# Modulated-norm trunk with recurrent, windowed and stick-breaking heads and output projection

A Trainium2 kernel in Tile, and a series of changes to it. Each change is traced through the code, then its result is given.

The kernel normalises and modulates `x` into split high and low parts `hh` and `hl`, then runs a chunked recurrent stage (`m_*`), a windowed attention with sinks (`a_*`) and a stick-breaking attention (`s_*`). Their gated outputs are multiplied by `w_out`. Projections are cut into small pieces by `Filler`, so that `fill(n)` puts matmuls between the steps of the attention stages. The PE runs in printed order under `tc.manual_schedule`, while pools with a fixed `bufs` per tag give out SBUF slots and PSUM banks. Deferred work is queued with `later` and issued by `tick`, which is how each stick-breaking scan in `rest` follows its scores.

## The inputs

The reference program's inputs, by name, type and shape:

~~~text
x: float32 [1, 1024, 1024]
c: float32 [1, 1024]
w_mod: float32 [1, 1024, 3072]
b_mod: float32 [1, 3072]
g_pre: float32 [1, 1024]
g_post: float32 [1, 1024]
w_in: float32 [1, 1024, 3208]
m_conv_w: float32 [1, 4, 384]
m_conv_b: float32 [1, 384]
m_wq: float32 [1, 4, 96, 96]
m_wk: float32 [1, 4, 96, 96]
m_b_i: float32 [1, 4]
m_b_f: float32 [1, 4]
m_norm_g: float32 [1, 384]
m_skip: float32 [1, 384]
a_sinks: float32 [1, 6]
w_out: float32 [1, 1024, 1024]
~~~

## The kernel

This version passes the check below. Parts that the changes do not touch are left out, as marked.

~~~python
from contextlib import ExitStack
import numpy as np
import concourse.bass as bass
import concourse.tile as tile
from concourse import mybir
from concourse._compat import with_exitstack
from concourse.masks import make_identity
F32 = mybir.dt.float32
F32R = mybir.dt.float32r
AF = mybir.ActivationFunctionType
ALU = mybir.AluOpType
AX = mybir.AxisListType
PSUM = bass.MemoryType.PSUM
P = 128
D = 1024
S = 1024
KT = 8
NT = 8
EPS = 1e-6
NEG = -1.0e30
MH, MD = 4, 96
AH = 6
SH = 4
MIF = 392
AVSV = 384
C_BSH, C_BSC, C_GPRE, C_C = 0, 8, 16, 24
C_CW, C_CB, C_NG, C_SKIP, C_SINK = 32, 44, 47, 50, 53
NCOLS = 59
WPRI, EPRI = 400, 200
GF = (40, 24, 36, 0)
PM = 12
MF = (12, 5, 5, 4)
AF_ = (4, 5, 4)
NPOOL = 3
SF = (6, 6.6, 2)
SL = 3
SGB = 8
@with_exitstack
def trunk(ctx: ExitStack, tc, x, w_ss, w_gate, rows, cols, w_mu, w_mif, w_dm, w_av, wqk, bif, alibi, w_out,
          out):
    nc = tc.nc
    V, A, G, T = nc.vector, nc.scalar, nc.gpsimd, nc.tensor
    def pool(name, bufs=1, side="left", space=None, stack=ctx):
        kw = dict(name=name, bufs=bufs, reuse_waits="tile")
        if space is not None:
            kw["space"] = space
        else:
            kw["side"] = side
        return stack.enter_context(tc.tile_pool(**kw))
    def f32(ap):
        return ap.bitcast(F32) if ap.dtype == F32R else ap
    def load(dst, src):
        nc.sync.dma_start(f32(dst), f32(src))
    store = load
    def split(dst_h, dst_l, src, e_hi, e_lo):
        e_hi(dst_h, src)
        e_lo.tensor_tensor(out=dst_l, in0=src, in1=dst_h.bitcast(F32), op=ALU.subtract)
    ctx.enter_context(tc.manual_schedule(engines={mybir.EngineType.PE}))
    cp = pool("const")
    cp.tile([P, 8], F32, name="pad")
    identr = cp.tile([P, P], F32R, name="ident")
    ident = identr.bitcast(F32)
    mkr = cp.tile([P, P], F32R, name="mkr")
    col = cp.tile([P, NCOLS], F32, name="col")
    mhalf = cp.tile([P, MH], F32, name="mhalf")
    G.memset(mhalf, -0.5)
    mzero = cp.tile([P, 1], F32, name="mzero")
    G.memset(mzero, 0.0)
    sel = cp.tile([P, 1], F32, name="sel")
# ... lines 70 to 72 left out
    csil = cp.tile([P, KT], F32, name="csil")
    gbc = cp.tile([P, D], F32, name="gbc")
    fps_stk = ExitStack()
    fps = pool("fps", bufs=2, space=PSUM, stack=fps_stk)
    def fbank(name):
        return fps.tile([P, 512], F32, tag="f", name=name)
    dram = lambda name, shape, dt=F32R: tc.dram_tile(shape, dt, name=name)
    d_qh, d_ql = dram("d_qh", [2, P, S]), dram("d_ql", [2, P, S])
    d_kh, d_kl = dram("d_kh", [2, P, S]), dram("d_kl", [2, P, S])
    d_aqh, d_aql = dram("d_aqh", [3, P, S]), dram("d_aql", [3, P, S])
    d_akh, d_akl = dram("d_akh", [1, P, S]), dram("d_akl", [1, P, S])
    d_v = dram("d_v", [NT, P, 6, P])
    d_m, d_wi = dram("d_m", [32, P], F32), dram("d_wi", [32, P], F32)
    d_ym, d_ya = dram("d_ym", [3, P, S], F32), dram("d_ya", [3, P, S], F32)
    d_yh, d_yl = dram("d_yh", [KT, P, S]), dram("d_yl", [KT, P, S])
    h_stk = ExitStack()
    hp = pool("ht", stack=h_stk)
    hh = hp.tile([P, KT, S], F32R, name="hh")
    hl = hp.tile([P, KT, S], F32R, name="hl")
    mpad_stk = ExitStack()
    mpp = pool("mpp", side="right", stack=mpad_stk)
    mup = mpp.tile([P, 3, S + 3], F32, name="mup")
# ... lines 95 to 98 left out
    xT = sp.tile([P, KT, S], F32, name="xT")
    csil32 = sp.tile([P, KT, 32], F32, name="csil32")
    id0 = sp.tile([P, P], F32, name="id0")
    make_identity(nc, id0)
    V.tensor_copy(identr, id0)
    mk = sp.tile([P, P], F32, name="mk")
# ... lines 105 to 109 left out
    ET = mybir.EngineType
    order.enter_context(tc.manual_schedule(engines={ET.DVE, ET.Activation, ET.Pool, ET.SP}))
    xt_, xs_, wmu, wmu32, mod_w, mod_t, mod_s = {}, {}, {}, {}, {}, {}, {}
    def x_load(i):
        xt_[i] = xp.tile([P, D], F32, tag="xt", bufs=8, name=f"xt{i}")
        load(xt_[i], x[i * P:(i + 1) * P, :])
    def x_sq(i):
        junk = xp.tile([P, D], F32, tag="junk", bufs=1, name=f"junk{i}")
        ss, v, r = (sp.tile([P, 1], F32, tag=z, bufs=4, name=f"{z}{i}") for z in ("ss", "var", "rstd"))
        A.activation(junk, xt_[i], AF.Square, accum_out=ss)
        xs_[i] = (ss, v, r)
    def x_var(i):
        ss, v, r = xs_[i]
        V.tensor_scalar(out=v, in0=ss, scalar1=1.0 / D, scalar2=EPS, op0=ALU.mult, op1=ALU.add)
        G.tensor_tensor(out=r, in0=v, in1=mhalf[:, 0:1], op=ALU.pow)
    def x_scale(i):
        V.tensor_scalar(out=xt_[i], in0=xt_[i], scalar1=xs_[i][2], scalar2=None, op0=ALU.mult)
    def x_turn(i):
        for g in range(2):
            ps = sps.tile([P, 512], F32, tag="b", name=f"xps{i}_{g}")
            for q in range(4):
                k = g * 4 + q
                T.transpose(ps[:, q * P:(q + 1) * P], xt_[i][:, k * P:(k + 1) * P], ident)
            dst = xT[:, g * 4:(g + 1) * 4, i * P:(i + 1) * P]
            src = ps.rearrange("p (a b) -> p a b", a=4)
            if g == 1:
                V.tensor_copy(dst, src)
            else:
                A.copy(dst, src)
    def mu_load(k):
        wmu32[k] = sp.tile([P, 384], F32, tag="wmu", bufs=4, name=f"wmu{k}")
        load(wmu32[k], w_mu[k])
    def mu_w(k):
        wh = sp.tile([P, 384], F32R, tag="wmuh", bufs=3, name=f"wmuh{k}")
        wl = sp.tile([P, 384], F32R, tag="wmul", bufs=3, name=f"wmul{k}")
        split(wh, wl, wmu32[k], A.copy, G)
        wmu[k] = (wh, wl)
    def mod_load(k):
        mod_w[k] = []
        for q in range(2):
            w = sp.tile([P, 4, 256], F32, tag="wm", bufs=7, name=f"wm{k}_{q}")
            load(w, w_ss[k][:, 4 * q:4 * q + 4, :])
            mod_w[k] += [w[:, i, :] for i in range(4)]
    def mod_rows(k):
        ps = fbank(f"mr{k}")
        for kin in range(KT):
            g = slice(32 * (kin % 4), 32 * (kin % 4) + 32)
            T.matmul(ps[g, 0:256], csil32[:, kin, :], mod_w[k][kin], start=(kin < 4), stop=(kin >= 4))
        r = sp.tile([P, 256], F32, tag="mr", bufs=2, name=f"mrow{k}")
        V.tensor_copy(r, ps[:, 0:256])
        mod_t[k] = r
    def mod_sum(k):
        ps = fbank(f"mps{k}")
        for j in range(2):
            T.matmul(ps[:, j:j + 1], mod_t[k][:, j * P:(j + 1) * P], sel, start=True, stop=True)
        sh = sp.tile([P, 1], F32, tag="sh", bufs=3, name=f"sh{k}")
        sc = sp.tile([P, 1], F32, tag="sc", bufs=3, name=f"sc{k}")
        V.tensor_scalar(out=sc, in0=ps[:, 1:2], scalar1=col[:, C_BSC + k:C_BSC + k + 1],
                        scalar2=col[:, C_GPRE + k:C_GPRE + k + 1], op0=ALU.add, op1=ALU.mult)
        V.tensor_tensor(out=sh, in0=ps[:, 0:1], in1=col[:, C_BSH + k:C_BSH + k + 1], op=ALU.add)
        mod_s[k] = (sh, sc)
    def mod_h(k, n):
        sh, sc = mod_s[k]
        t = slice(n * 512, (n + 1) * 512)
        h = sp.tile([P, 512], F32, tag="h", bufs=4, name=f"h{k}_{n}")
        V.tensor_scalar(out=h, in0=xT[:, k, t], scalar1=sc, scalar2=sh, op0=ALU.mult, op1=ALU.add)
        A.activation(hh[:, k, t], xT[:, k, t], AF.Identity, bias=sh, scale=sc)
        (V if n else G).tensor_tensor(out=hl[:, k, t], in0=h, in1=hh[:, k, t].bitcast(F32), op=ALU.subtract)
    mu_acc = [[None, None] for _ in range(3)]
    def mu_mm(k, n):
        if k == 0:
            for j in range(3):
                mu_acc[j][n] = sps.tile([P, 512], F32, tag="b" if n else "m", name=f"mu{j}_{n}")
        t = slice(n * 512, (n + 1) * 512)
        wh, wl = wmu[k]
        for w, h in ((wh, hh), (wl, hh), (wh, hl)):
            for j in range(3):
                cs = slice(j * P, (j + 1) * P)
                T.matmul(mu_acc[j][n], w[:, cs], h[:, k, t], start=(k == 0 and w is wh and h is hh),
                         stop=(k == KT - 1 and h is hl))
# ... lines 190 to 236 left out
    def prep_load(key, src, shape, tok=False):
        n = int(np.prod(shape))
        p, w, nw = (tw, "t", 4) if tok else (fw, "w", 2)
        size = 2 * MIF if tok else D
        z = p.tile([P, size], F32, tag=w + "32", bufs=2, name=f"w_{key}")
        with tc.high_priority(offset=0 if tok else WPRI):
            load(z[:, 0:n], src)
        wready[key] = (z, n, shape, p, w, nw, size)
    def prep_split(key, tok=False):
        z, n, shape, p, w, nw, size = wready[key]
        with tc.high_priority(offset=0 if tok else WPRI):
            wh = p.tile([P, size], F32R, tag=w + "hi", bufs=nw, name=f"wh_{key}")
            wl = p.tile([P, size], F32R, tag=w + "lo", bufs=nw, name=f"wl_{key}")
            A.copy(wh[:, 0:n], z[:, 0:n])
            for a, b in ((0, n // 2), (n // 2, n)):
                G.tensor_tensor(out=wl[:, a:b], in0=z[:, a:b], in1=wh.bitcast(F32)[:, a:b], op=ALU.subtract)
        wready[key] = [q[:, 0:n].rearrange("p (a b) -> p a b", a=shape[0]) for q in (wh, wl)]
    def prep(key, src, shape, tok=False):
        prep_load(key, src, shape, tok)
        prep_split(key, tok)
# ... lines 257 to 282 left out
    class ProjD:
        def __init__(self, ti, evac, pre=None, halves=(0, 1)):
            self.ti, self.evac, self.pre, self.halves = ti, evac, pre, halves
        def prep(self, stage):
            if self.halves[0] == 0:
                if stage == 0:
                    prep_load(f"d{self.ti}", w_dm[self.ti], (KT, P))
                else:
                    prep_split(f"d{self.ti}")
# ... lines 292 to 305 left out
        def __init__(self, src, N, name, evac):
            self.src, self.N, self.name, self.evac = src, N, name, evac
        def prep(self, stage):
            for b in range(4):
                if stage == 0 or f"{self.name}{b}" in wready:
                    continue
                prep(f"{self.name}{b}", self.src[b], (2, self.N), tok=True)
# ... lines 313 to 325 left out
    class Filler:
        def __init__(self, items):
            self.items, self.at, self.gen, self.m = list(items), 0, None, 0
            self.prep(0, 0)
            self.prep(0, 1)
        def prep(self, at, stage):
            if at < len(self.items):
                self.items[at].prep(stage)
        def __call__(self, n, until=99):
            while n > 0 and self.at < min(len(self.items), until):
                if self.gen is None:
                    self.prep(self.at + 1, 0)
                    self.gen, self.m = self.items[self.at].run(), 0
                    next(self.gen)
                n, self.m = n - 1, self.m + 1
                if self.m == PM:
                    self.prep(self.at + 1, 1)
                if next(self.gen, 0) == 0:
                    self.at, self.gen = self.at + 1, None
        def through(self, until):
            self(1 << 30, until)
    def evac_hl(dh, dl, j, scale, name):
        def f(ps, n, t, arg):
            h = stg.tile([P, 512], F32R, tag="sh", bufs=2, name=f"sh_{name}{j}_{n}")
            l = stg.tile([P, 512], F32R, tag="sl", bufs=2, name=f"sl_{name}{j}_{n}")
            A.activation(h, ps, AF.Copy, scale=scale)
            V.scalar_tensor_tensor(out=l, in0=ps, scalar=scale, in1=h.bitcast(F32), op0=ALU.mult,
                                   op1=ALU.subtract)
            store(dh[j, :, t], h)
            store(dl[j, :, t], l)
        return f
    def evac_v(ps, i):
        h = stg.tile([P, 512], F32R, tag="sh", bufs=2, name=f"vsh{i}")[:, 0:384]
        l = stg.tile([P, 512], F32R, tag="sl", bufs=2, name=f"vsl{i}")[:, 0:384]
        split(h, l, ps[:, 0:384], A.copy, V)
        store(d_v[i][:, :, 0:64], h.rearrange("p (h d) -> p h d", h=6))
        store(d_v[i][:, :, 64:128], l.rearrange("p (h d) -> p h d", h=6))
    m2_stk = ExitStack()
    ml2 = pool("ml2", stack=m2_stk)
    cu = ml2.tile([P, 3, S], F32, name="cu")
    ones = ml2.tile([P, P], F32, name="ones")
    V.memset(ones, 1.0)
    v97 = ml2.tile([P, NT, MH, MD + 1], F32, name="v97")
    G.memset(v97[:, :, :, MD:MD + 1], 1.0)
    igf = ml2.tile([P, 2, 32], F32, name="igf")
    def evac_mif(ps, i):
        A.copy(v97[:, i, :, 0:MD], ps[:, 0:384].rearrange("p (h d) -> p h d", h=MH))
        A.copy(igf[:, :, 4 * i:4 * i + 4], ps[:, 384:392].rearrange("p (a h) -> p a h", a=2))
    late, due, clock = ([], []), {}, [0]
    def later(n, f):
        due.setdefault(clock[0] + n, []).append(f)
    def tick():
        clock[0] += 1
        for f in due.pop(clock[0], ()):
            f()
    def from_dram(d, j):
        def src(n, t):
            z = gst.tile([P, 512], F32, tag="ymr", bufs=3, name=f"{d.name}r{j}_{n}")
            load(z, d[j, :, t])
            return z
        return src
    def gated(dst_j, name):
        def f(ps, n, t, src):
            sg = gst.tile([P, 512], F32, tag="gs", bufs=2, name=f"gs_{name}{n}")
# ... lines 390 to 392 left out
            def rest():
                if dst_j >= 6:
                    late[n].append(lambda: split(hh[:, dst_j, t], hl[:, dst_j, t], y, A.copy, V))
                    return
                h = stg.tile([P, 512], F32R, tag="sh", bufs=2, name=f"sh_{name}_{n}")
                l = stg.tile([P, 512], F32R, tag="sl", bufs=2, name=f"sl_{name}_{n}")
                split(h, l, y, A.copy, G)
                store(d_yh[dst_j, :, t], h)
                store(d_yl[dst_j, :, t], l)
            later(1, lambda: G.tensor_tensor(out=y, in0=y, in1=sg, op=ALU.mult))
            later(2, rest)
        return f
    fill = Filler([ProjT(w_mif, MIF, "mif", evac_mif), ProjD(7, evac_hl(d_akh, d_akl, 0, 1.0, "ak")),
                   ProjT(w_av, AVSV, "av", evac_v)]
                  + [ProjD(4 + j, evac_hl(d_aqh, d_aql, j, 0.125, "aq")) for j in range(3)]
                  + [z for j in range(2) for z in (ProjD(j, evac_hl(d_qh, d_ql, j, 0.125, "sq")),
                                                   ProjD(2 + j, evac_hl(d_kh, d_kl, j, 1.0, "sk")))]
                  + [ProjD(8 + j, gated(j, f"mz{j}"), from_dram(d_ym, j)) for j in range(3)]
                  + [ProjD(11 + j, gated(3 + j, f"az{j}"), from_dram(d_ya, j)) for j in range(3)]
                  + [ProjD(14 + j, gated(6 + j, f"sz{j}"), lambda n, t, j=j: ys[:, j, t], halves=hs)
                     for j, hs in ((0, (0, 1)), (1, (0,)), (1, (1,)))])
    I_AV, I_AQ, I_SQ, I_MZ, I_SZ, I_SZ1 = 2, 3, 6, 10, 16, 18
    I_SZ0 = 17
    sstk.close()
    fill(1)
    cvp_stk = ExitStack()
    cvp = pool("cvp", stack=cvp_stk)
    for j in range(3):
        V.tensor_scalar(out=cu[:, j, :], in0=mup[:, j, 0:S], scalar1=col[:, C_CW + 4 * j:C_CW + 4 * j + 1],
                        scalar2=col[:, C_CB + j:C_CB + j + 1], op0=ALU.mult, op1=ALU.add)
        for tap in range(1, 4):
            V.scalar_tensor_tensor(out=cu[:, j, :], in0=mup[:, j, tap:tap + S],
                                   scalar=col[:, C_CW + 4 * j + tap:C_CW + 4 * j + tap + 1], in1=cu[:, j, :],
                                   op0=ALU.mult, op1=ALU.add)
        sg = cvp.tile([P, S], F32, tag="sg", bufs=3, name=f"cusg{j}")
        A.activation(sg, cu[:, j, :], AF.Sigmoid)
        G.tensor_tensor(out=cu[:, j, :], in0=cu[:, j, :], in1=sg, op=ALU.mult)
    cvp_stk.close()
    fill.through(1)
    mps_stk = ExitStack()
    mps = pool("mps", bufs=1, space=PSUM, stack=mps_stk)
    def trbank(name):
        return mps.tile([P, 512], F32, tag="tr", bufs=2, name=name)
    gstk = ExitStack()
    gp_ = pool("gp", side="right", stack=gstk)
    def gate_row():
        gacc = gp_.tile([P, D], F32, name="gacc")
        rowb = gp_.tile([P, 2, D], F32, name="rowb")
        load(rowb, rows.partition_broadcast(P))
        for k in range(KT):
            w = gw.tile([P, D], F32, tag="wg", bufs=4, name=f"wg{k}")
            load(w, w_gate[k])
            c = csil[:, k:k + 1]
            if k == 0:
                V.tensor_scalar(out=gacc, in0=w, scalar1=c, scalar2=None, op0=ALU.mult)
            else:
                V.scalar_tensor_tensor(out=gacc, in0=w, scalar=c, in1=gacc, op0=ALU.mult, op1=ALU.add)
        return gacc, rowb
    def gate_sum():
        A.activation(rowb[:, 1, :], rowb[:, 1, :], AF.Copy, scale=float(D) ** 0.5)
        for n in range(2):
            cs = slice(n * 512, (n + 1) * 512)
            ps = trbank(f"gbps{n}")
            T.matmul(ps, ones, gacc[:, cs], start=True, stop=True)
            V.tensor_tensor(out=gbc[:, cs], in0=ps, in1=rowb[:, 0, cs], op=ALU.add)
            G.tensor_tensor(out=gbc[:, cs], in0=gbc[:, cs], in1=rowb[:, 1, cs], op=ALU.mult)
    gm = ml2.tile([MD, MH, MD], F32, name="gm")
    bi = ml2.tile([32, 2], F32, name="bi")
# ... lines 461 to 463 left out
    Q = lambda name, sh=(32, P): mgp.tile(list(sh), F32, name=name)
# ... lines 465 to 518 left out
    carry = ml2.tile([MD, 32], F32, name="carry")
# ... lines 520 to 523 left out
    tcol = ml2.tile([P, 96], F32, name="tcol")
# ... lines 525 to 527 left out
    CUP = [(0, 0, 0, 96), (1, 0, 96, 32), (1, 1, 0, 64), (2, 1, 64, 64), (2, 2, 0, 32), (3, 2, 32, 96)]
# ... lines 529 to 531 left out
    def m_load(c):
        p = mw if c else ml2
        if c % 2 == 0:
            z = p.tile([MD, MH, 2 * P], F32, tag="cuh", bufs=2 if c else 1, name=f"cuh{c}")
            at = [0] * MH
            for h, j, p0, n in CUP:
                load(z[at[h]:at[h] + n, h, :], cu[p0:p0 + n, j, c * P:(c + 2) * P])
                at[h] += n
            cuh[c], cuh[c + 1] = z[:, :, 0:P], z[:, :, P:2 * P]
        c4 = slice(4 * c, 4 * c + 4)
        mbc = p.tile([P, MH, P], F32, tag="mbc", bufs=2 if c else 1, name=f"mbc{c}")
        load(mbc, d_m[c4, :].partition_broadcast(P))
        wib = None
        if c > 0:
            wib = mw.tile([MD, MH, P], F32, tag="wib", name=f"wib{c}")
            load(wib, d_wi[c4, :].partition_broadcast(MD))
        e_ = p.tile([P, MH, P], F32, tag="e", bufs=2 if c else 1, name=f"e{c}")
        V.tensor_tensor(out=e_, in0=acol[:, c4].unsqueeze(2).to_broadcast([P, MH, P]), in1=mbc, op=ALU.subtract)
        G.affine_select(out=e_, in_=e_, pattern=[[0, MH], [1, P]], base=0, channel_multiplier=-1,
                        compare_op=ALU.is_ge, fill=NEG)
        A.activation(e_, e_, AF.Exp)
        st[c] = dict(wib=wib, e=e_)
    m_load(0)
    gw_stk = ExitStack()
    gw = pool("gw", stack=gw_stk)
    gacc, rowb = gate_row()
    fill(GF[3])
    fill.through(I_AQ)
    gate_sum()
    gw_stk.close()
# ... lines 562 to 566 left out
    bias_a = al0.tile([P, AH, 2 * P], F32, name="bias_a")
    load(bias_a, alibi)
    mw_stk = ExitStack()
    mo = pool("mo", bufs=2, stack=mw_stk)
    mw = pool("mw", bufs=2, stack=mw_stk)
    def m_qk(c):
        d, kc = st[c], cuh[c]
        qps = trbank(f"qps{c}")
        for h in range(MH):
            T.matmul(qps[0:MD, h * P:(h + 1) * P], gm[:, h, :], kc[:, h, :], start=True, stop=True)
        d["q1"] = mw.tile([MD, MH, P], F32, tag="q1", name=f"q1_{c}")
        with tc.high_priority(offset=WPRI + 50):
            A.copy(d["q1"], heads(qps[0:MD, :], MH))
        if c > 0:
            d["q2"] = mw.tile([MD, MH, P], F32, tag="q2", name=f"q2_{c}")
            V.tensor_tensor(out=d["q2"], in0=heads(qps[0:MD, :], MH), in1=d["wib"], op=ALU.mult)
        if c < NT - 1:
            kps = trbank(f"kps{c}")
            for j in range(3):
                T.transpose(kps[:, j * P:(j + 1) * P], cu[:, j, c * P:(c + 1) * P], ident)
            d["ku"] = mw.tile([P, MH, MD], F32, tag="ku", name=f"ku{c}")
            V.tensor_tensor(out=d["ku"], in0=heads(kps[:, 0:384], MH),
                            in1=wscol[:, 4 * c:4 * c + 4].unsqueeze(2).to_broadcast([P, MH, MD]), op=ALU.mult)
    def m_sc(c):
        d, kc = st[c], cuh[c]
        ps = mps.tile([P, 512], F32, tag="s", name=f"sps{c}")
        for h in range(MH):
            T.matmul(ps[:, h * P:(h + 1) * P], kc[:, h, :], d["q1"][:, h, :], start=True, stop=True)
        d["am"] = mw.tile([P, MH, P], F32, tag="am", name=f"am{c}")
        V.tensor_tensor(out=d["am"], in0=heads(ps, MH), in1=d["e"], op=ALU.mult)
        if c < NT - 1:
            cps = mps.tile([P, 512], F32, tag="c", name=f"cps{c}")
            for h in range(MH):
                T.matmul(cps[0:MD, h * E1:(h + 1) * E1], d["ku"][:, h, :], v97[:, c, h, :], start=True, stop=True)
            cv = heads(cps[0:MD, 0:MH * E1], MH)
            cn = mw.tile([MD, MH, E1], F32, tag="cn", name=f"cn{c}")
            if c == 0:
# ... lines 604 to 609 left out
    def m_num(c):
        d = st[c]
        nps = mps.tile([P, 512], F32, tag="n", name=f"nps{c}")
# ... lines 613 to 618 left out
        num = mo.tile([P, MH, E1], F32, tag="num", name=f"num{c}")
# ... lines 620 to 622 left out
        sm = mo.tile([P, 3, MH], F32, tag="sm", name=f"sm{c}")
# ... lines 624 to 633 left out
        d["hn"] = mo.tile([P, MH, MD], F32, tag="hn", name=f"hn{c}")
        V.tensor_tensor(out=d["hn"], in0=num[:, :, 0:MD], in1=r_.unsqueeze(2).to_broadcast([P, MH, MD]),
                        op=ALU.mult)
    def m_y(c):
# ... lines 638 to 640 left out
        yps = mps.tile([P, 512], F32, tag="y", name=f"yps{c}")
        for j in range(3):
            T.transpose(yps[:, j * P:(j + 1) * P], hf[:, j * P:(j + 1) * P], ident)
        ym = cu[:, :, tt]
        G.tensor_tensor(out=ym, in0=ym, in1=col[:, C_SKIP:C_SKIP + 3].unsqueeze(2).to_broadcast([P, 3, P]),
                        op=ALU.mult)
        for j in range(3):
            V.scalar_tensor_tensor(out=ym[:, j, :], in0=yps[:, j * P:(j + 1) * P],
                                   scalar=col[:, C_NG + j:C_NG + j + 1], in1=ym[:, j, :], op0=ALU.mult,
                                   op1=ALU.add)
        store(d_ym[:, :, tt].rearrange("j p t -> p j t"), ym)
    heads_of = lambda d: d.rearrange("j (q r) t -> r (j q) t", r=64)
    at_, pr_ = {}, {}
    def a_load(i):
        t2 = slice(i * P, (i + 2) * P)
        kb = max(0, i - 1)
        kr, nr = slice(kb * P, (i + 2) * P), i + 2 - kb
        p = al0 if i % 4 == 0 else al1
        ka = p.tile([P, 2, 2, 3 * P], F32R, tag="ka", bufs=1, name=f"ka{i}")
        qa = p.tile([P, AH, 2 * P], F32R, tag="qa", bufs=1, name=f"qa{i}")
        va = p.tile([P, 3, 2, P], F32R, tag="va", bufs=1, name=f"va{i}")
        load(qa[0:64], heads_of(d_aqh)[:, :, t2])
        load(qa[64:128], heads_of(d_aql)[:, :, t2])
        for n, d in enumerate((d_akh, d_akl)):
            for q in range(2):
                load(ka[q * 64:(q + 1) * 64, :, n, 0:nr * P], heads_of(d)[:, :, kr])
        load(va[:, 0:nr], d_v[kb:i + 2, :, 0:2, :].rearrange("b p h d -> p b h d"))
        for q in range(2):
            k0 = max(0, i + q - 1)
            at_[i + q] = dict(q=qa[:, :, q * P:(q + 1) * P], nb=i + q + 1 - k0, kb=k0 - kb, ka=ka, va=va)
    fill.through(I_AQ + 1)
    for c in range(NT):
        m_qk(c)
        if c + 1 < NT:
            m_load(c + 1)
        fill(MF[1], I_MZ)
        m_sc(c)
        fill(MF[2], I_MZ)
        if c == NT - 2:
            fill.through(I_SQ)
            a_load(0)
        m_num(c)
        if c > 0:
            m_y(c - 1)
        fill(MF[3], I_MZ)
    fill(MF[0], I_MZ)
    m_y(NT - 1)
    mw_stk.close()
# ... lines 689 to 693 left out
    al1 = pool("al1", side="right", stack=al_stk)
    ap_ = pool("ap", stack=astk)
    bstk = ExitStack()
    bps = pool("bps", bufs=1, space=PSUM, stack=bstk)
    turn_ = {}
    def bank(kind, banks, name):
        n = turn_[kind] = turn_.get(kind, -1) + 1
        return bps.tile([P, 512], F32, tag=f"b{banks[n % len(banks)]}", name=name)
    sink = col[:, C_SINK:C_SINK + AH]
    def a_z(i, h2):
        d = at_[i]
        nk = d["nb"] * P
        if h2 == 0:
            d["zb"] = ap_.tile([P, AH, 2 * P], F32, tag="zb", bufs=3, name=f"zb{i}")
            d["mx"] = ap_.tile([P, 4 * AH], F32, tag="mx", bufs=3, name=f"mx{i}")
# ... lines 709 to 719 left out
    def a_stat(i):
        d = at_[i]
        return [d["mx"][:, q * AH:(q + 1) * AH] for q in range(4)]
    def a_max(i):
        m_, nm, sm, es = a_stat(i)
        V.tensor_tensor(out=m_, in0=m_, in1=sink, op=ALU.max)
        V.tensor_scalar(out=nm, in0=m_, scalar1=-1.0, scalar2=None, op0=ALU.mult)
        V.tensor_tensor(out=es, in0=sink, in1=m_, op=ALU.subtract)
    def a_exp(i, hs):
        m_, nm, sm, es = a_stat(i)
        d = at_[i]
        nk = d["nb"] * P
        if 0 in hs:
            A.activation(es, es, AF.Exp)
        for h in hs:
            z = d["zb"][:, h, 0:nk]
            A.activation(z, z, AF.Exp, bias=nm[:, h:h + 1], accum_out=sm[:, h:h + 1])
    def a_norm(i):
        m_, nm, sm, es = a_stat(i)
        d = at_[i]
        nk = d["nb"] * P
        V.tensor_tensor(out=sm, in0=sm, in1=es, op=ALU.add)
        V.reciprocal(out=sm, in_=sm)
        for h in (0, 3, 1, 4, 2, 5):
            z = d["zb"][:, h, 0:nk]
            (G if h >= 6 - NPOOL else V).tensor_scalar(out=z, in0=z, scalar1=sm[:, h:h + 1], scalar2=None, op0=ALU.mult)
    def a_t(i, kv, b):
        if b >= at_[i]["nb"]:
            return
        tp = bank("tp", (2, 3), f"atp{i}_{kv}_{b}")[:, 0:3 * P].rearrange("p (a b) -> p a b", a=3)
        for q in range(3):
            T.transpose(tp[:, q, :], at_[i]["zb"][:, kv * 3 + q, b * P:(b + 1) * P], ident)
        ph = ap_.tile([P, 3, P], F32R, tag="ph", bufs=4, name=f"ph{i}_{kv}_{b}")
        pl = ap_.tile([P, 3, P], F32R, tag="pl", bufs=4, name=f"pl{i}_{kv}_{b}")
        split(ph, pl, tp, A.copy, V)
        pr_[i, kv, b] = (ph, pl)
    def a_pv(i, kv, b):
        d = at_[i]
        if b >= d["nb"]:
            return
        if b == 0:
            d["o", kv] = bank("ao", (4, 5), f"ao{i}_{kv}")[:, 0:3 * P].rearrange("p (a b) -> p a b", a=3)
        if kv == 0 and b == 0:
            d["ya"] = ap_.tile([64, AH, P], F32, tag="ya", bufs=2, name=f"ya{i}")
        ph, pl = pr_.pop((i, kv, b))
        ops, vt = d["o", kv], d["va"][:, d["kb"] + b, kv, :]
        T.matmul(ops, vt, ph, start=(b == 0), stop=False)
        T.matmul(ops, vt, pl, start=False, stop=(b == d["nb"] - 1))
        if b < d["nb"] - 1:
            return
        ya = d["ya"]
        tmp = ap_.tile([64, 3, P], F32, tag="atmp", bufs=2, name=f"atmp{i}_{kv}")
        A.copy(tmp, ops[64:128])
        V.tensor_tensor(out=ya[:, 3 * kv:3 * kv + 3, :], in0=ops[0:64], in1=tmp, op=ALU.add)
        if kv == 1:
            store(heads_of(d_ya)[:, :, i * P:(i + 1) * P], ya)
    def s_load(h):
        p = kpa if h % 2 == 0 else kp
        qs = p.tile([P, S], F32R, tag="qs", bufs=1, name=f"qs{h}")
        kh = p.tile([P, S], F32R, tag="kh", bufs=1, name=f"kh{h}")
        kl = p.tile([P, S], F32R, tag="kl", bufs=1, name=f"kl{h}")
        vh = p.tile([P, NT, P], F32R, tag="vh", bufs=1, name=f"vh{h}")
        j, p0 = h // 2, (h % 2) * 64
        for z, a, b in ((qs, d_qh, d_ql), (kh, d_kh, d_kh), (kl, d_kl, d_kl)):
            load(z[0:64], a[j, p0:p0 + 64, :])
            load(z[64:128], b[j, p0:p0 + 64, :])
        load(vh, d_v[:, :, 2 + h, :].rearrange("b p d -> p b d"))
        sh_[h] = (qs, kh, kl, vh)
    sh_, attn, op_t = {}, {}, {}
    lag = []
    for i in range(2):
        for h2 in range(3):
            a_z(i, h2)
            fill(AF_[0], I_MZ)
            if i == 1:
                a_exp(0, (2 * h2, 2 * h2 + 1))
        a_max(i)
    a_norm(0)
    for i in range(NT):
        if i % 2 == 0 and i + 2 < NT:
            a_load(i + 2)
        if i == NT - 2:
            fill.through(I_SQ + 2)
            s_load(0)
        nb = at_[i]["nb"]
        for n in range(4):
            if n < 3 and i + 2 < NT:
                a_z(i + 2, n)
            fill(AF_[1] if i < NT - 1 else AF_[1] + 3, I_MZ if i < NT - 1 else I_SZ)
            if i == NT - 1:
                tick()
            if n % 2 < nb:
                a_t(i, n // 2, n % 2)
                lag.append((i, n // 2, n % 2))
            if n < 2 and i + 1 < NT:
                a_exp(i + 1, range(3 * n, 3 * n + 3))
            if n == 2 and i + 1 < NT:
                a_norm(i + 1)
            if len(lag) > 3:
                a_pv(*lag.pop(0))
            if n == 2 and i + 2 < NT:
                a_max(i + 2)
    for step in lag:
        fill(AF_[2], I_SZ)
        tick()
        a_pv(*step)
    astk.close()
    al_stk.close()
    g_stk = ExitStack()
    ysp = pool("ysp", side="right", stack=g_stk)
    ys = ysp.tile([P, 2, S], F32, name="ys")
    kstk = ExitStack()
    kp = pool("kp", side="right", stack=kstk)
    def s_z(h, i, lo, nxt):
        qs, kh, kl, _ = sh_[h]
        w = min(512, (i + 1) * P - lo)
        zps = bank("z", (0, 1, 4), f"z{h}_{i}_{lo}")
        qt = qs[:, i * P:(i + 1) * P]
        T.matmul(zps[:, 0:w], qt, kh[:, lo:lo + w], start=True, stop=False)
        T.matmul(zps[:, 0:w], qt, kl[:, lo:lo + w], start=False, stop=nxt is not None)
        if nxt is None:
            T.matmul(zps[:, w - P:w], identr, mkr, start=False, stop=True)
        sg = kp.tile([P, 512], F32, tag="sg", bufs=SGB, name=f"sg{h}_{i}_{lo}")
        pr = kp.tile([P, 513], F32, tag="pr", bufs=4, name=f"pr{h}_{i}_{lo}")
        A.activation(sg[:, 0:w], zps[:, 0:w], AF.Sigmoid)
        A.activation(zps[:, 0:w], zps[:, 0:w], AF.Sigmoid, scale=-1.0)
        attn[h, i, lo // 512] = sg
        if nxt is None:
            V.memset(pr[:, w:w + 1], 1.0)
        else:
            V.tensor_copy(pr[:, w:w + 1], nxt)
        def rest():
            rev = lambda z: z[:, 0:w][:, ::-1]
            V.tensor_tensor_scan(out=rev(pr), data0=rev(zps), data1=mzero[:, 0:1].to_broadcast([P, w]),
                                 initial=1.0 if nxt is None else nxt, op0=ALU.mult, op1=ALU.add)
            (G if w > 256 and (h > 0 or i > 3) else V).tensor_tensor(out=sg[:, 0:w], in0=sg[:, 0:w], in1=pr[:, 1:w + 1], op=ALU.mult)
        later(1, rest)
        return pr[:, 0:1]
    def s_t(h, pair, g):
        tp = bank("tp", (2, 3), f"tp{h}_{pair}_{g}").rearrange("p (a b) -> p a b", a=2)
        last = g == pair
        for bb in range(2):
            b = 2 * g + bb
            for ti in range(2):
                i = 2 * pair + ti
                if b <= i:
                    T.transpose(tp[:, bb, ti * P:(ti + 1) * P],
                                attn[h, i, b // 4][:, (b % 4) * P:(b % 4 + 1) * P], ident)
        ah = kp.tile([P, 2, 256], F32R, tag="ah", bufs=SL + 1, name=f"ah{h}_{pair}_{g}")
        al = kp.tile([P, 2, 256], F32R, tag="al", bufs=SL + 1, name=f"al{h}_{pair}_{g}")
        for sl in (((slice(None), 0), (slice(None), 1, slice(P, 256))) if last else ((slice(None),),)):
            split(ah[sl], al[sl], tp[sl], A.copy, V)
        op_t[h, pair, g] = (ah, al)
    def s_pv(h, pair, g):
        quad, vh = pair // 2, sh_[h][3]
        if pair % 2 == 0 and g == pair:
            op_t[h, quad] = bank(f"o{quad}", (5 if h < SH - 1 or quad == 0 else 4,), f"ops{h}_{quad}")
        ops = op_t[h, quad]
        ah, al = op_t.pop((h, pair, g))
        for bb in range(2):
            b = 2 * g + bb
            c0 = P if (g == pair and bb == 1) else 0
            o = ops[:, (pair % 2) * 256 + c0:(pair % 2) * 256 + 256]
            T.matmul(o, vh[:, b, :], ah[:, bb, c0:256], start=(b == 2 * pair), stop=False)
            T.matmul(o, vh[:, b, :], al[:, bb, c0:256], start=False, stop=(b == 1))
        if pair % 2 == 1 and g == 0:
            p0 = (h % 2) * 64
            t = slice(quad * 512, (quad + 1) * 512)
            tmp = kp.tile([P, 512], F32, tag="otmp", bufs=1, name=f"otmp{h}_{quad}")
            A.copy(tmp[p0:p0 + 64, :], ops[64:128, :])
            V.tensor_tensor(out=ys[p0:p0 + 64, h // 2, t], in0=ops[0:64, :], in1=tmp[p0:p0 + 64, :], op=ALU.add)
    steps = [(h, pair, g) for h in range(SH) for pair in range(4) for g in range(pair, -1, -1)]
    pieces = [(h, i, lo) for h in range(SH) for pair in range(4) for lo in range(pair // 2 * 512, -1, -512)
              for i in (2 * pair, 2 * pair + 1)]
    uses = {p: [s for s, (h, pair, g) in enumerate(steps) if h == p[0] and pair == p[1] // 2 and g // 2 == p[2] // 512]
            for p in pieces}
    nxt, done = {}, 0
    def z_piece():
        nonlocal done
        h, i, lo = pieces[done]
        if h not in sh_:
            s_load(h)
        nxt[h, i] = s_z(h, i, lo, nxt.get((h, i)))
        done += 1
    for _ in range(4):
        z_piece()
        fill(SF[0], I_SZ)
        tick()
    lag, total = [], 0.0
    for s, step in enumerate(steps):
        if step[1] == 1 and step[2] == 1 and step[0] + 1 < SH:
            s_load(step[0] + 1)
        assert all(done > n for n, p in enumerate(pieces) if uses[p][0] <= s)
        s_t(*step)
        lag.append(step)
        for _ in range(SF[2]):
            if done < len(pieces) and (done < SGB or uses[pieces[done - SGB]][-1] <= s):
                z_piece()
        total += SF[1]
        fill(int(total), I_SZ if step[0] < SH - 1 else I_SZ0)
        total -= int(total)
        if len(lag) > SL:
            s_pv(*lag.pop(0))
        tick()
    for step in lag:
        fill(4, I_SZ0)
        s_pv(*step)
        tick()
    for _ in range(3):
        tick()
# ... lines 930 to 933 left out
    woh = wop.tile([P, KT, D], F32R, name="woh")
    wol = wop.tile([P, KT, D], F32R, name="wol")
    def wo_load(k):
        w = wop.tile([P, D], F32, tag="wo", bufs=2, name=f"wo{k}")
        load(w, w_out[k])
        split(woh[:, k, :], wol[:, k, :], w, A.copy, V if k % 2 else G)
    def y_load(n):
        t = slice(n * 512, (n + 1) * 512)
        for _ in range(3):
            tick()
        for z in late[n]:
            z()
        for k in range(6):
            load(hh[:, k, t], d_yh[k, :, t])
            load(hl[:, k, t], d_yl[k, :, t])
    for k in range(4):
        wo_load(k)
    fill.through(I_SZ1)
    y_load(0)
    for k in range(4, KT):
        wo_load(k)
    fill.through(99)
    y_load(1)
    fw_stk.close()
# ... lines 958 to 961 left out
    def out_mm(i, n, k):
        t, cs = slice(i * P, (i + 1) * P), slice(n * 512, (n + 1) * 512)
        if k == 0:
            pso[i, n] = fbank(f"op{i}_{n}") if i % 4 == 3 else ops_.tile([P, 512], F32, tag="op", name=f"op{i}_{n}")
        o = pso[i, n]
        T.matmul(o, hh[:, k, t], woh[:, k, cs], start=(k == 0), stop=False)
        T.matmul(o, hl[:, k, t], woh[:, k, cs], start=False, stop=False)
        T.matmul(o, hh[:, k, t], wol[:, k, cs], start=False, stop=(k == KT - 1))
    def out_fin(i):
        t = slice(i * P, (i + 1) * P)
        xr = op_.tile([P, D], F32, tag="xr", bufs=2, name=f"xr{i}")
        load(xr, x[t, :])
        st = op_.tile([P, 4], F32, tag="st", bufs=2, name=f"st{i}")
        ot = op_.tile([P, D], F32, tag="ot", bufs=2, name=f"ot{i}")
        for n in range(2):
            cs = slice(n * 512, (n + 1) * 512)
            sj = op_.tile([P, 512], F32, tag="sj", bufs=2, name=f"sj{i}_{n}")
# ... lines 979 to 1001 left out
def lay_out(inputs):
# ... lines 1003 to 1022 left out
    bif = np.stack([np.tile(f["m_b_i"][0], NT), np.tile(f["m_b_f"][0], NT)], axis=1)
# ... lines 1024 to 1030 left out
def kernel(**inputs):
# ... lines 1032 to 1035 left out
    for name, a in lay_out(inputs).items():
        a = np.ascontiguousarray(a)
        arrays[f"in_{name}_dram"] = a
        args.append(nc.dram_tensor(f"in_{name}_dram", a.shape, mybir.dt.from_np(a.dtype), kind="ExternalInput").ap())
    args.append(nc.dram_tensor("out_0_dram", (S, D), F32, kind="ExternalOutput").ap())
# ... lines 1041 to 1045 left out
~~~

## The check

Each version is built for the chip and then run in the instruction-level simulator with its race detector on. The run must end, and the outputs must be finite and agree with the reference within bounds. A version can fail by a data race (a PSUM bank conflict among them), a semaphore race, a deadlock, NaN or inf, wrong values, a read of memory that it has not written, or a refusal by the build. The simulator fills memory that was never written with NaN and refuses most reads of bytes that still belong to an earlier tile. Tile gives a tile its slot at its first write; tiles of one tag take their slots in the order in which the code first writes them, while other ready work may be reordered; a deadlock over slots is found when the kernel is built.

## Change 1, to the kernel above

~~~diff
--- before.py
+++ after.py
@@ -780,9 +780,14 @@
         kl = p.tile([P, S], F32R, tag="kl", bufs=1, name=f"kl{h}")
         vh = p.tile([P, NT, P], F32R, tag="vh", bufs=1, name=f"vh{h}")
         j, p0 = h // 2, (h % 2) * 64
-        for z, a, b in ((qs, d_qh, d_ql), (kh, d_kh, d_kh), (kl, d_kl, d_kl)):
-            load(z[0:64], a[j, p0:p0 + 64, :])
-            load(z[64:128], b[j, p0:p0 + 64, :])
+        odd = lambda z, o: z.rearrange("p (a b c) -> p a b c", b=2, c=P)[:, :, o, :]
+        for o in range(2):
+            for n, d in enumerate((d_qh, d_ql)):
+                q0 = 64 * (n ^ o)
+                load(odd(qs[q0:q0 + 64, :], o), odd(d[j, p0:p0 + 64, :], o))
+        for z, d in ((kh, d_kh), (kl, d_kl)):
+            for q0 in (0, 64):
+                load(z[q0:q0 + 64], d[j, p0:p0 + 64, :])
         load(vh, d_v[:, :, 2 + h, :].rearrange("b p d -> p b d"))
         sh_[h] = (qs, kh, kl, vh)
     sh_, attn, op_t = {}, {}, {}
@@ -830,15 +835,23 @@
     ys = ysp.tile([P, 2, S], F32, name="ys")
     kstk = ExitStack()
     kp = pool("kp", side="right", stack=kstk)
-    def s_z(h, i, lo, nxt):
+    def s_mm(h, i, lo):
         qs, kh, kl, _ = sh_[h]
+        zs = []
+        for n in range(2):
+            w = min(512, (i + n + 1) * P - lo)
+            zs.append((bank("z", (0, 1, 4), f"z{h}_{i + n}_{lo}"), w, qs[:, (i + n) * P:(i + n + 1) * P],
+                       lo + 512 >= (i + n + 1) * P))
+        for zps, w, qt, diag in zs:
+            T.matmul(zps[:, 0:w], qt, kh[:, lo:lo + w], start=True, stop=False)
+            if diag:
+                T.matmul(zps[:, w - P:w], identr, mkr, start=False, stop=False)
+        for n, (zps, w, qt, diag) in enumerate(zs):
+            r = slice(64 * n, 64 * n + 64)
+            T.matmul(zps[:, 0:w], qt[r], kl[r, lo:lo + w], start=False, stop=True)
+        return [z[0] for z in zs]
+    def s_z(h, i, lo, nxt, zps):
         w = min(512, (i + 1) * P - lo)
-        zps = bank("z", (0, 1, 4), f"z{h}_{i}_{lo}")
-        qt = qs[:, i * P:(i + 1) * P]
-        T.matmul(zps[:, 0:w], qt, kh[:, lo:lo + w], start=True, stop=False)
-        T.matmul(zps[:, 0:w], qt, kl[:, lo:lo + w], start=False, stop=nxt is not None)
-        if nxt is None:
-            T.matmul(zps[:, w - P:w], identr, mkr, start=False, stop=True)
         sg = kp.tile([P, 512], F32, tag="sg", bufs=SGB, name=f"sg{h}_{i}_{lo}")
         pr = kp.tile([P, 513], F32, tag="pr", bufs=4, name=f"pr{h}_{i}_{lo}")
         A.activation(sg[:, 0:w], zps[:, 0:w], AF.Sigmoid)
@@ -899,11 +912,12 @@
         h, i, lo = pieces[done]
         if h not in sh_:
             s_load(h)
-        nxt[h, i] = s_z(h, i, lo, nxt.get((h, i)))
-        done += 1
-    for _ in range(4):
+        for n, zps in enumerate(s_mm(h, i, lo)):
+            nxt[h, i + n] = s_z(h, i + n, lo, nxt.get((h, i + n)), zps)
+        done += 2
+    for _ in range(2):
         z_piece()
-        fill(SF[0], I_SZ)
+        fill(2 * SF[0], I_SZ)
         tick()
     lag, total = [], 0.0
     for s, step in enumerate(steps):
@@ -912,8 +926,8 @@
         assert all(done > n for n, p in enumerate(pieces) if uses[p][0] <= s)
         s_t(*step)
         lag.append(step)
-        for _ in range(SF[2]):
-            if done < len(pieces) and (done < SGB or uses[pieces[done - SGB]][-1] <= s):
+        for _ in range(SF[2] // 2):
+            if done < len(pieces) and (done < SGB or uses[pieces[done + 1 - SGB]][-1] <= s):
                 z_piece()
         total += SF[1]
         fill(int(total), I_SZ if step[0] < SH - 1 else I_SZ0)
~~~

The change stores `qs` with its halves swapped for odd query blocks, issues the score matmuls of two blocks together in `s_mm`, and multiplies `kl` by one 64-row half of `qs`. Two things are to be checked: whether rows `r` of `qs` hold the `d_qh` half for each block, and whether both banks that `s_mm` takes from `(0, 1, 4)` have had their earlier readers issued.

`odd(z, o)` picks the 128-column blocks of parity `o`. `q0 = 64 * (n ^ o)` puts `d_qh` in rows 0–63 for even blocks and rows 64–127 for odd ones, with `d_ql` in the other half. Every pair of pieces starts at an even `i`, so `n` in `s_mm` is the block's parity and `r` selects the `d_qh` rows. `kh` and `kl` repeat their 64 rows, so the 128-row product with `kh` ignores the swap. Only the low-times-low term is dropped, a term that `mu_mm` omits too.

`bank` deals 0, 1, then 4, 0, then 1, 4, so the two tiles of a call never share a bank. Each tile's last reader is the scan in `rest`. `SF[2] // 2` is 1, so a `tick()` separates any two `z_piece` calls and issues both scans, which also write `pr[:, 0:1]` before the next piece reads it. Bank 4 passes to `ops` for `h = 3` only in step 36; the 48 pieces end in step 32.

Verdict: it passes the check.

Result: the version passed the check.

## Change 2, on top of change 1

~~~diff
--- before.py
+++ after.py
@@ -926,8 +926,8 @@
         assert all(done > n for n, p in enumerate(pieces) if uses[p][0] <= s)
         s_t(*step)
         lag.append(step)
-        for _ in range(SF[2] // 2):
-            if done < len(pieces) and (done < SGB or uses[pieces[done + 1 - SGB]][-1] <= s):
+        for _ in range(SF[2]):
+            if done < len(pieces) and (done < SGB or uses[pieces[done - SGB]][-1] <= s):
                 z_piece()
         total += SF[1]
         fill(int(total), I_SZ if step[0] < SH - 1 else I_SZ0)
~~~

The change lets each step call `z_piece` up to `SF[2]` times instead of `SF[2] // 2`, and tests `uses` at `done - SGB`. Two things are to be checked: whether the scan in `rest` that writes `pr[:, 0:1]` is issued before a later `s_z` reads that column as `nxt`, and whether every bank of `(0, 1, 4)` has its last reader issued before `s_mm` takes it again.

`SF[2]` is 2, and `tick()` runs once, at the end of a step. The version it starts from leaves `done` at 4 before the loop. In step 0 the test `done < SGB` admits both calls (4 < 8, 6 < 8): first pieces `(0, 4, 512)` and `(0, 5, 512)`, then `(0, 4, 0)` and `(0, 5, 0)`.

For `(0, 4, 512)`, `w` is 128 and only `V.memset(pr[:, w:w + 1], 1.0)` has written its `pr`, in column 128. Its scan waits in `later(1, rest)` for the tick. Piece `(0, 4, 0)` then issues `V.tensor_copy(pr[:, w:w + 1], nxt)`, which reads column 0 ahead of that scan. `pr` has four slots and the tile of `(0, 4, 512)` is the fifth, so column 0 still belongs to piece `(0, 0, 0)`. The read is refused; a chip would take a stale value.

The eighth bank taken is bank 1, whose scan for `(0, 4, 512)` is also unissued. That scan needs no later matmul, so the bank is merely waited for.

Verdict: it reads memory that it has not written, or goes out of bounds.

Result: the version read memory that it had not written, or went out of bounds.

~~~text
RuntimeError: Attempt to read data for sbuf tensor pr0_4_512_3570 (id: 508) accessed memory that's potentially conflicting with
  - pr0_0_0_3472 (line 856, id: 491)
~~~

## Change 3, to the kernel above

~~~diff
--- before.py
+++ after.py
@@ -424,7 +424,7 @@
             V.scalar_tensor_tensor(out=cu[:, j, :], in0=mup[:, j, tap:tap + S],
                                    scalar=col[:, C_CW + 4 * j + tap:C_CW + 4 * j + tap + 1], in1=cu[:, j, :],
                                    op0=ALU.mult, op1=ALU.add)
-        sg = cvp.tile([P, S], F32, tag="sg", bufs=3, name=f"cusg{j}")
+        sg = cvp.tile([P, S], F32, tag="sg", bufs=2, name=f"cusg{j}")
         A.activation(sg, cu[:, j, :], AF.Sigmoid)
         G.tensor_tensor(out=cu[:, j, :], in0=cu[:, j, :], in1=sg, op=ALU.mult)
     cvp_stk.close()
@@ -886,8 +886,9 @@
             p0 = (h % 2) * 64
             t = slice(quad * 512, (quad + 1) * 512)
             tmp = kp.tile([P, 512], F32, tag="otmp", bufs=1, name=f"otmp{h}_{quad}")
-            A.copy(tmp[p0:p0 + 64, :], ops[64:128, :])
-            V.tensor_tensor(out=ys[p0:p0 + 64, h // 2, t], in0=ops[0:64, :], in1=tmp[p0:p0 + 64, :], op=ALU.add)
+            with tc.high_priority(offset=EPRI):
+                A.copy(tmp[p0:p0 + 64, :], ops[64:128, :])
+                V.tensor_tensor(out=ys[p0:p0 + 64, h // 2, t], in0=ops[0:64, :], in1=tmp[p0:p0 + 64, :], op=ALU.add)
     steps = [(h, pair, g) for h in range(SH) for pair in range(4) for g in range(pair, -1, -1)]
     pieces = [(h, i, lo) for h in range(SH) for pair in range(4) for lo in range(pair // 2 * 512, -1, -512)
               for i in (2 * pair, 2 * pair + 1)]
~~~

The change gives the `sg` tiles of the convolution stage two slots instead of three and raises the priority of the copy and add that evacuate `ops` in `s_pv`. Two things are to be checked: whether the third `cusg` tile gets its slot only after the multiply has read the first, and whether the raised pair keeps its order around the single `otmp` slot and the `ops` bank.

The convolution loop makes three `cusg` tiles. Each is written by `A.activation(sg, cu[:, j, :], AF.Sigmoid)` and read only by the `G.tensor_tensor` that follows. With two slots, the tile for `j = 2` needs one at its sigmoid, and the slot of `j = 0` is released when that tile's multiply is done. That multiply needs only the taps and sigmoid of `j = 0`, all earlier in the code, so the wait always ends.

`tc.high_priority(offset=EPRI)` changes which ready instruction is picked, not what makes it ready. `A.copy` still depends on the matmuls into `ops`, which the PE issues in printed order, and the add still depends on `tmp` and `ops`. `otmp` has one slot: the next quad's copy must wait for this add, and tiles of one tag are first written in code order. The next `ops` tile on `b5` waits for both readers, which depend on nothing behind it. Every quad carries the same offset, and each writes its own part of `ys`.

Verdict: it passes the check.

Result: the version passed the check.

## Change 4, to the kernel above

~~~diff
--- before.py
+++ after.py
@@ -57,7 +57,6 @@
         e_lo.tensor_tensor(out=dst_l, in0=src, in1=dst_h.bitcast(F32), op=ALU.subtract)
     ctx.enter_context(tc.manual_schedule(engines={mybir.EngineType.PE}))
     cp = pool("const")
-    cp.tile([P, 8], F32, name="pad")
     identr = cp.tile([P, P], F32R, name="ident")
     ident = identr.bitcast(F32)
     mkr = cp.tile([P, P], F32R, name="mkr")
@@ -424,7 +423,7 @@
             V.scalar_tensor_tensor(out=cu[:, j, :], in0=mup[:, j, tap:tap + S],
                                    scalar=col[:, C_CW + 4 * j + tap:C_CW + 4 * j + tap + 1], in1=cu[:, j, :],
                                    op0=ALU.mult, op1=ALU.add)
-        sg = cvp.tile([P, S], F32, tag="sg", bufs=3, name=f"cusg{j}")
+        sg = cvp.tile([P, S], F32, tag="sg", bufs=2, name=f"cusg{j}")
         A.activation(sg, cu[:, j, :], AF.Sigmoid)
         G.tensor_tensor(out=cu[:, j, :], in0=cu[:, j, :], in1=sg, op=ALU.mult)
     cvp_stk.close()
@@ -569,6 +568,31 @@
     mw_stk = ExitStack()
     mo = pool("mo", bufs=2, stack=mw_stk)
     mw = pool("mw", bufs=2, stack=mw_stk)
+    CUP = [(0, 0, 0, 96), (1, 0, 96, 32), (1, 1, 0, 64), (2, 1, 64, 64), (2, 2, 0, 32), (3, 2, 32, 96)]
+    E1 = MD + 1
+    heads = lambda z, n: z.rearrange("p (h d) -> p h d", h=n)
+    cuh, st, cstate = {}, {}, {}
+    def m_load(c):
+        if c % 2 == 0:
+            z = mw.tile([MD, MH, 2 * P], F32, tag="cuh", name=f"cuh{c}")
+            at = [0] * MH
+            for h, j, p0, n in CUP:
+                load(z[at[h]:at[h] + n, h, :], cu[p0:p0 + n, j, c * P:(c + 2) * P])
+                at[h] += n
+            cuh[c], cuh[c + 1] = z[:, :, 0:P], z[:, :, P:2 * P]
+        c4 = slice(4 * c, 4 * c + 4)
+        mbc = mw.tile([P, MH, P], F32, tag="mbc", name=f"mbc{c}")
+        load(mbc, d_m[c4, :].partition_broadcast(P))
+        wib = None
+        if c > 0:
+            wib = mw.tile([MD, MH, P], F32, tag="wib", name=f"wib{c}")
+            load(wib, d_wi[c4, :].partition_broadcast(MD))
+        e_ = mw.tile([P, MH, P], F32, tag="e", name=f"e{c}")
+        V.tensor_tensor(out=e_, in0=acol[:, c4].unsqueeze(2).to_broadcast([P, MH, P]), in1=mbc, op=ALU.subtract)
+        G.affine_select(out=e_, in_=e_, pattern=[[0, MH], [1, P]], base=0, channel_multiplier=-1,
+                        compare_op=ALU.is_ge, fill=NEG)
+        A.activation(e_, e_, AF.Exp)
+        st[c] = dict(wib=wib, e=e_)
     def m_qk(c):
         d, kc = st[c], cuh[c]
         qps = trbank(f"qps{c}")
@@ -668,6 +692,7 @@
         for q in range(2):
             k0 = max(0, i + q - 1)
             at_[i + q] = dict(q=qa[:, :, q * P:(q + 1) * P], nb=i + q + 1 - k0, kb=k0 - kb, ka=ka, va=va)
+    m_load(0)
     fill.through(I_AQ + 1)
     for c in range(NT):
         m_qk(c)
@@ -760,7 +785,7 @@
         if b == 0:
             d["o", kv] = bank("ao", (4, 5), f"ao{i}_{kv}")[:, 0:3 * P].rearrange("p (a b) -> p a b", a=3)
         if kv == 0 and b == 0:
-            d["ya"] = ap_.tile([64, AH, P], F32, tag="ya", bufs=2, name=f"ya{i}")
+            d["ya"] = ap_.tile([P, 3, P], F32, tag="ya", bufs=2, name=f"ya{i}")
         ph, pl = pr_.pop((i, kv, b))
         ops, vt = d["o", kv], d["va"][:, d["kb"] + b, kv, :]
         T.matmul(ops, vt, ph, start=(b == 0), stop=False)
@@ -768,11 +793,17 @@
         if b < d["nb"] - 1:
             return
         ya = d["ya"]
-        tmp = ap_.tile([64, 3, P], F32, tag="atmp", bufs=2, name=f"atmp{i}_{kv}")
-        A.copy(tmp, ops[64:128])
-        V.tensor_tensor(out=ya[:, 3 * kv:3 * kv + 3, :], in0=ops[0:64], in1=tmp, op=ALU.add)
+        tmp = ap_.tile([P, 3, P], F32, tag="atmp", bufs=2, name=f"atmp{i}_{kv}")
+        for par in range(2):
+            hs = [q for q in range(3) if (kv * 3 + q) % 2 == par]
+            qs_ = slice(hs[0], hs[-1] + 1, 2)
+            j0 = (kv * 3 + hs[0]) // 2
+            js = slice(j0, j0 + len(hs))
+            pp = slice(par * 64, par * 64 + 64)
+            A.copy(tmp[pp, js, :], ops[64:128, qs_, :])
+            V.tensor_tensor(out=ya[pp, js, :], in0=ops[0:64, qs_, :], in1=tmp[pp, js, :], op=ALU.add)
         if kv == 1:
-            store(heads_of(d_ya)[:, :, i * P:(i + 1) * P], ya)
+            store(d_ya[:, :, i * P:(i + 1) * P].rearrange("j p t -> p j t"), ya)
     def s_load(h):
         p = kpa if h % 2 == 0 else kp
         qs = p.tile([P, S], F32R, tag="qs", bufs=1, name=f"qs{h}")
~~~

The change drops `pad`, gives `cusg` two slots, redefines `m_load` on `mw` with a second `m_load(0)`, and builds `ya` on 128 partitions. Two things are to be checked: whether the second `m_load(0)` reads unmodified `cu` and fits the two slots of each `mw` tag, and whether `pp`, `js` and `qs_` put all six heads where `d_ya` expects them.

In the printed lines `cu` is last written before the loop by the convolution's multiply; its only later writer there, `m_y`, is first called at `c = 1`. The second `m_load(0)` stands before the loop, so it reads the same `cu` as the first. It fills the new `cuh` and `st` that `m_qk` and `m_sc` look up. `e` for chunk 2 is requested after `m_qk(1)`, when `m_sc(0)` and `m_num(0)`, the users of chunk 0's `e`, already stand before it. `cuh` for chunk 4 comes after `m_qk(3)`, with `m_sc(1)` behind it. Two slots suffice. `pad` was never accessed, and the third `cusg` needs only the first one's multiply.

For `kv = 0`, heads 0 and 2 go to rows 0–63 at `js` 0:2, and head 1 to rows 64–127 at 0:1. For `kv = 1`, head 4 goes to rows 0–63 at 2:3, and heads 3 and 5 to rows 64–127 at 1:3. Head 2j + `par` thus sits at block j, row half `par`, which is the layout `heads_of` gives `d_ya`. All six places are written before the store, and every operand spans 64 partitions.

Verdict: it passes the check.

Result: the version passed the check.

## Change 5, to the kernel above

~~~diff
--- before.py
+++ after.py
@@ -870,18 +870,31 @@
         for sl in (((slice(None), 0), (slice(None), 1, slice(P, 256))) if last else ((slice(None),),)):
             split(ah[sl], al[sl], tp[sl], A.copy, V)
         op_t[h, pair, g] = (ah, al)
-    def s_pv(h, pair, g):
+    def s_pv(*two):
+        for st in two:
+            s_ph(*st)
+        for st in two:
+            s_pl(*st)
+    def s_ph(h, pair, g):
         quad, vh = pair // 2, sh_[h][3]
         if pair % 2 == 0 and g == pair:
             op_t[h, quad] = bank(f"o{quad}", (5 if h < SH - 1 or quad == 0 else 4,), f"ops{h}_{quad}")
+        ops = op_t[h, quad]
+        ah, al = op_t[h, pair, g]
+        for bb in range(2):
+            b = 2 * g + bb
+            c0 = P if (g == pair and bb == 1) else 0
+            o = ops[:, (pair % 2) * 256 + c0:(pair % 2) * 256 + 256]
+            T.matmul(o, vh[:, b, :], ah[:, bb, c0:256], start=(b == 2 * pair), stop=False)
+    def s_pl(h, pair, g):
+        quad, vh = pair // 2, sh_[h][3]
         ops = op_t[h, quad]
         ah, al = op_t.pop((h, pair, g))
         for bb in range(2):
             b = 2 * g + bb
             c0 = P if (g == pair and bb == 1) else 0
-            o = ops[:, (pair % 2) * 256 + c0:(pair % 2) * 256 + 256]
-            T.matmul(o, vh[:, b, :], ah[:, bb, c0:256], start=(b == 2 * pair), stop=False)
-            T.matmul(o, vh[:, b, :], al[:, bb, c0:256], start=False, stop=(b == 1))
+            o = ops[64 * bb:64 * bb + 64, (pair % 2) * 256 + c0:(pair % 2) * 256 + 256]
+            T.matmul(o, vh[:, b, 0:64], al[:, bb, c0:256], start=False, stop=(g == 0))
         if pair % 2 == 1 and g == 0:
             p0 = (h % 2) * 64
             t = slice(quad * 512, (quad + 1) * 512)
@@ -918,12 +931,12 @@
         total += SF[1]
         fill(int(total), I_SZ if step[0] < SH - 1 else I_SZ0)
         total -= int(total)
-        if len(lag) > SL:
-            s_pv(*lag.pop(0))
+        if len(lag) > SL + 1:
+            s_pv(lag.pop(0), lag.pop(0))
         tick()
-    for step in lag:
+    while lag:
         fill(4, I_SZ0)
-        s_pv(*step)
+        s_pv(*(lag.pop(0) for _ in range(min(2, len(lag)))))
         tick()
     for _ in range(3):
         tick()
~~~

The change splits `s_pv` into `s_ph` and `s_pl`, runs them over two steps at a time, and sends the `al` products to alternating 64-row halves of `ops`. Two things are to be checked: whether the first step's `ops` is finished before `s_ph` of the second takes the same bank, and whether `start=True` in `s_ph` leaves set the written-bits that a pending `s_pl` needs.

`steps` begins `(0, 0, 0)`, `(0, 1, 1)`, `(0, 1, 0)`, `(0, 2, 2)`. `len(lag) > SL + 1` first holds in step 4 and next in step 6, so the second call pairs `(0, 1, 0)` with `(0, 2, 2)`. Both quads of `h = 0` use tag `b5`, and `bps` has `bufs=1`. `s_ph(0, 2, 2)` opens quad 1's tile, and its first matmul needs that bank. Quad 0 holds it until its last `al` matmuls, the copy to `tmp` and the add to `ys`, all inside `s_pl(0, 1, 0)`, which comes after both `s_ph`. The PE keeps printed order, so the matmul waits for matmuls behind it. Step 6's `al` waits as well: the four slots belong to steps 2 to 5.

In the first call, `s_ph(0, 1, 1)` uses `start=True` in pair 0's bank. The Trainium skill's "PSUM — Partial Sum Buffer" says this clears the bits of the whole bank in the written quadrants, so the pending `s_pl(0, 0, 0)` would overwrite. The slot circle stops the build first.

Verdict: it deadlocks.

Result: the version deadlocked.

~~~text
DeadlockException: Deadlock detected!
Tile vh2_4014 (needed by I-4021, InstDMACopy from kernel.py::53) is waiting for a slot of tag 'vh' of pool 'kpa' (bufs=1); all of that tag's slots are held by vh0_3223.
Tile qs3_4411 (needed by I-4415, InstDMACopy from kernel.py::53) is waiting for a slot of tag 'qs' of pool 'kp' (bufs=1); all of that tag's slots are held by qs1_3594.
Tile kh3_4412 (needed by I-4417, InstDMACopy from kernel.py::53) is waiting for a slot of tag 'kh' of pool 'kp' (bufs=1); all of that tag's slots are held by kh1_3595.
Tile kl3_4413 (needed by I-4419, InstDMACopy from kernel.py::53) is waiting for a slot of tag 'kl' of pool 'kp' (bufs=1); all of that tag's slots are held by kl1_3596.
[cut]
~~~

## Change 6, to the kernel above

~~~diff
--- before.py
+++ after.py
@@ -780,9 +780,14 @@
         kl = p.tile([P, S], F32R, tag="kl", bufs=1, name=f"kl{h}")
         vh = p.tile([P, NT, P], F32R, tag="vh", bufs=1, name=f"vh{h}")
         j, p0 = h // 2, (h % 2) * 64
-        for z, a, b in ((qs, d_qh, d_ql), (kh, d_kh, d_kh), (kl, d_kl, d_kl)):
-            load(z[0:64], a[j, p0:p0 + 64, :])
-            load(z[64:128], b[j, p0:p0 + 64, :])
+        odd = lambda z, o: z.rearrange("p (a b c) -> p a b c", b=2, c=P)[:, :, o, :]
+        for o in range(2):
+            for n, d in enumerate((d_qh, d_ql)):
+                q0 = 64 * (n ^ o)
+                load(odd(qs[q0:q0 + 64, :], o), odd(d[j, p0:p0 + 64, :], o))
+        for z, d in ((kh, d_kh), (kl, d_kl)):
+            for q0 in (0, 64):
+                load(z[q0:q0 + 64], d[j, p0:p0 + 64, :])
         load(vh, d_v[:, :, 2 + h, :].rearrange("b p d -> p b d"))
         sh_[h] = (qs, kh, kl, vh)
     sh_, attn, op_t = {}, {}, {}
@@ -865,23 +870,36 @@
                 if b <= i:
                     T.transpose(tp[:, bb, ti * P:(ti + 1) * P],
                                 attn[h, i, b // 4][:, (b % 4) * P:(b % 4 + 1) * P], ident)
-        ah = kp.tile([P, 2, 256], F32R, tag="ah", bufs=SL + 1, name=f"ah{h}_{pair}_{g}")
-        al = kp.tile([P, 2, 256], F32R, tag="al", bufs=SL + 1, name=f"al{h}_{pair}_{g}")
+        ah = kp.tile([P, 2, 256], F32R, tag="ah", bufs=SL + 2, name=f"ah{h}_{pair}_{g}")
+        al = kp.tile([P, 2, 256], F32R, tag="al", bufs=SL + 2, name=f"al{h}_{pair}_{g}")
         for sl in (((slice(None), 0), (slice(None), 1, slice(P, 256))) if last else ((slice(None),),)):
             split(ah[sl], al[sl], tp[sl], A.copy, V)
         op_t[h, pair, g] = (ah, al)
-    def s_pv(h, pair, g):
+    def s_pv(*two):
+        for st in two:
+            s_ph(*st)
+        for st in two:
+            s_pl(*st)
+    def s_ph(h, pair, g):
         quad, vh = pair // 2, sh_[h][3]
         if pair % 2 == 0 and g == pair:
             op_t[h, quad] = bank(f"o{quad}", (5 if h < SH - 1 or quad == 0 else 4,), f"ops{h}_{quad}")
+        ops = op_t[h, quad]
+        ah, al = op_t[h, pair, g]
+        for bb in range(2):
+            b = 2 * g + bb
+            c0 = P if (g == pair and bb == 1) else 0
+            o = ops[:, (pair % 2) * 256 + c0:(pair % 2) * 256 + 256]
+            T.matmul(o, vh[:, b, :], ah[:, bb, c0:256], start=(b == 2 * pair), stop=False)
+    def s_pl(h, pair, g):
+        quad, vh = pair // 2, sh_[h][3]
         ops = op_t[h, quad]
         ah, al = op_t.pop((h, pair, g))
         for bb in range(2):
             b = 2 * g + bb
             c0 = P if (g == pair and bb == 1) else 0
-            o = ops[:, (pair % 2) * 256 + c0:(pair % 2) * 256 + 256]
-            T.matmul(o, vh[:, b, :], ah[:, bb, c0:256], start=(b == 2 * pair), stop=False)
-            T.matmul(o, vh[:, b, :], al[:, bb, c0:256], start=False, stop=(b == 1))
+            o = ops[64 * bb:64 * bb + 64, (pair % 2) * 256 + c0:(pair % 2) * 256 + 256]
+            T.matmul(o, vh[:, b, 0:64], al[:, bb, c0:256], start=False, stop=(g == 0))
         if pair % 2 == 1 and g == 0:
             p0 = (h % 2) * 64
             t = slice(quad * 512, (quad + 1) * 512)
@@ -918,12 +936,12 @@
         total += SF[1]
         fill(int(total), I_SZ if step[0] < SH - 1 else I_SZ0)
         total -= int(total)
-        if len(lag) > SL:
-            s_pv(*lag.pop(0))
+        if len(lag) > SL + 1:
+            s_pv(lag.pop(0), lag.pop(0))
         tick()
-    for step in lag:
+    while lag:
         fill(4, I_SZ0)
-        s_pv(*step)
+        s_pv(*(lag.pop(0) for _ in range(min(2, len(lag)))))
         tick()
     for _ in range(3):
         tick()
~~~

The change swaps the `qs` halves for odd blocks, gives `ah` and `al` `SL + 2` slots, and runs `s_pv` as `s_ph` then `s_pl` over two steps. Two things are to be checked: whether the unchanged `s_z` forms the same products from the swapped `qs`, and whether `s_ph` of the second step leaves the first step's `ops` bank and written-bits intact until its `s_pl` and evacuation.

`s_z` multiplies all 128 rows of `qt` by `kh` and then by `kl`, and both of those hold the same 64 rows in each half. Exchanging the `d_qh` and `d_ql` halves for odd blocks only permutes the contraction, so the products are the same.

`s_pv` runs when `lag` reaches five: in step 4 on steps 0 and 1, in step 6 on steps 2 and 3, `(0, 1, 0)` and `(0, 2, 2)`. Five `ah` and `al` slots cover that. The bank does not: `s_ph(0, 2, 2)` asks `b5`, with `bufs=1`, for quad 1 while quad 0's tile holds it. Quad 0 ends with the `al` matmuls, copy and add in `s_pl(0, 1, 0)`, issued after both `s_ph`. Under the PE's fixed order, quad 1's first matmul waits for a release that needs matmuls queued behind it: a deadlock.

The bits fail too. `s_ph(0, 1, 1)` has `start=True`, which by the Trainium skill's "PSUM — Partial Sum Buffer" clears the whole bank's bits, so `s_pl(0, 0, 0)` would overwrite pair 0's sum. The build stops before any values exist.

Verdict: it deadlocks.

Result: the version deadlocked.

~~~text
DeadlockException: Deadlock detected!
Tile vh2_4018 (needed by I-4027, InstDMACopy from kernel.py::53) is waiting for a slot of tag 'vh' of pool 'kpa' (bufs=1); all of that tag's slots are held by vh0_3223.
Tile qs3_4417 (needed by I-4421, InstDMACopy from kernel.py::53) is waiting for a slot of tag 'qs' of pool 'kp' (bufs=1); all of that tag's slots are held by qs1_3596.
Tile kh3_4418 (needed by I-4425, InstDMACopy from kernel.py::53) is waiting for a slot of tag 'kh' of pool 'kp' (bufs=1); all of that tag's slots are held by kh1_3597.
Tile kl3_4419 (needed by I-4427, InstDMACopy from kernel.py::53) is waiting for a slot of tag 'kl' of pool 'kp' (bufs=1); all of that tag's slots are held by kl1_3598.
[cut]
~~~
